# A change to a kernel

A Trainium2 kernel in Tile. Each change is traced through the code before it is run; then its result is given, and at the end why.

## The inputs

From the reference program:

~~~python
D_MODEL = 1024
BATCH = 1
SEQ = 512
DEPTH = 2
GRID_W = 64
CTX_LEN = 256
N_MIXERS = 2
N_HEADS = 16
HEAD_DIM = D_MODEL // N_HEADS
NA_KH = 8
NA_KW = 16
NA_QCB = NA_KW
NA_KCB = 2 * NA_KW
WA_KV_HEADS = 4
WA_GROUPS = N_HEADS // WA_KV_HEADS
WA_WINDOW = 128
WA_BLOCK = 128
D_FF = 2816
FFN_RES = 0.5
ROPE_BASE = 10000.0
N_MOD = 9
ALPHA = (2 * DEPTH) ** 0.25
BETA = (8 * DEPTH) ** -0.25
LN_EPS = 1e-5
NEG_INF = -1e30
N_NA_LAYERS = (DEPTH + 1) // 2
N_WA_LAYERS = DEPTH // 2
kernel_name = "hybrid_natten_swa_macaron_deepnorm"
_drawn_inputs = setup_inputs
def setup_inputs(seed: int = 0) -> dict:
    key = jax.random.key(seed)
    ks = jax.random.split(key, 16)
    f32 = jnp.float32
    dq = N_HEADS * HEAD_DIM
    dkv = WA_KV_HEADS * HEAD_DIM
    def nrm(k, shape, s):
        return jax.random.normal(k, shape, f32) * s
    return {
        "x": nrm(ks[0], (BATCH, SEQ, D_MODEL), 1.0),
        "c": nrm(ks[1], (BATCH, D_MODEL), 1.0),
        "ctx": nrm(ks[2], (BATCH, CTX_LEN, D_MODEL), 1.0),
        "c_ctx": nrm(ks[3], (D_MODEL,), 1.0),
        "w_mod": nrm(ks[4], (DEPTH, D_MODEL, N_MOD * D_MODEL), 0.5 * D_MODEL ** -0.5),
        "b_mod": nrm(ks[5], (DEPTH, N_MOD * D_MODEL), 0.02),
        "ln_g": 1.0 + nrm(ks[6], (DEPTH, 3, D_MODEL), 0.02),
        "ln_b": nrm(ks[7], (DEPTH, 3, D_MODEL), 0.02),
        "ffn_w_in": nrm(ks[8], (DEPTH, 2, D_MODEL, 2 * D_FF), D_MODEL ** -0.5),
        "ffn_w_out": nrm(ks[9], (DEPTH, 2, D_FF, D_MODEL), BETA * D_FF ** -0.5),
        "na_w_qkv": nrm(ks[10], (N_NA_LAYERS, D_MODEL, 3 * dq), D_MODEL ** -0.5),
        "na_w_o": nrm(ks[11], (N_NA_LAYERS, dq, D_MODEL), BETA * dq ** -0.5),
        "na_rpb": nrm(ks[12], (N_NA_LAYERS, N_HEADS, 2 * NA_KH - 1, 2 * NA_KW - 1), 0.1),
        "wa_w_qkv": nrm(ks[13], (N_WA_LAYERS, D_MODEL, dq + 2 * dkv), D_MODEL ** -0.5),
        "wa_w_o": nrm(ks[14], (N_WA_LAYERS, dq, D_MODEL), BETA * dq ** -0.5),
        "wa_sinks": nrm(ks[15], (N_WA_LAYERS, N_HEADS), 0.5),
    }
def setup_inputs(seed=0):
    import zlib
    import numpy as np
    out = dict(_drawn_inputs(seed))
    spreads = {}
    factors = {'ctx': 165.672, 'b_mod': 8.0, 'na_rpb': 58.878, 'wa_sinks': 178.929, 'c_ctx': 3.771}
    for name, (base, spread) in spreads.items():
        noise = np.random.default_rng([zlib.crc32(name.encode()), seed]).standard_normal(out[name].shape)
        drawn = base * np.exp(spread * noise) if base else spread * noise
        out[name] = __import__('jax').numpy.asarray(drawn.astype(out[name].dtype))
    for name, factor in factors.items():
        out[name] = (out[name] * factor).astype(out[name].dtype)
    return out
~~~

## The kernel

This version passes the check below. Parts that the changes do not touch are left out, as marked.

~~~python
import math
from contextlib import ExitStack
import concourse.bass as bass
import concourse.tile as tile
from concourse import mybir
from concourse._compat import with_exitstack
F32 = mybir.dt.float32
F32R = mybir.dt.float32r
BF16 = mybir.dt.bfloat16
I32 = mybir.dt.int32
AF = mybir.ActivationFunctionType
ALU = mybir.AluOpType
AX = mybir.AxisListType
PSUM = bass.MemoryType.PSUM
DRAM = bass.MemoryType.DRAM
P = 128
D = 1024
DT = D // P
NL = 512
NC = 256
NT = NL + NC
FF = 2816
NF = FF // P
NCH = NF // 2
EPS = 1e-5
ALPHA = 4.0 ** 0.25
BIG = 1e30
NH = 16
SLABS = 12
RING = 8
RAWS = 5
RW = 63
@with_exitstack
def hybrid_kernel(ctx: ExitStack, tc: tile.TileContext, h0, cc, crow, wmod, wmodt, bmod, lnp, wst,
                  rpbp, nmask, sinks, ropec, rmat, ident, wmask, out):
    nc = tc.nc
    cp = ctx.enter_context(tc.tile_pool(name="cp", bufs=1))
    rp = ctx.enter_context(tc.tile_pool(name="rp", bufs=1))
    wp = ctx.enter_context(tc.tile_pool(name="wp", bufs=1))
    tp = ctx.enter_context(tc.tile_pool(name="tp", bufs=1))
    pp = ctx.enter_context(tc.tile_pool(name="pp", bufs=1, space=PSUM))
    dp = ctx.enter_context(tc.tile_pool(name="dp", bufs=1, space=DRAM))
    banks = {"mm": 2, "s": 2, "c": 2, "t": 1, "o": 1}
    def bank(tag, nm):
        return pp.tile([P, 512], F32, tag=tag, name=nm, bufs=banks[tag])
    def t2(nm, tag="t2"):
        return tp.tile([P, 512], F32, tag=tag, name=nm, bufs={"t2": 6, "ln": 2, "sl": 2}[tag])
    c_sb = cp.tile([P, DT, 32], F32, name="c_sb")
    nc.sync.dma_start(c_sb[:], cc[:])
    idn = cp.tile([P, P], F32, name="idn")
    nc.scalar.dma_start(idn[:], ident[:])
    sel = cp.tile([P, 2], F32, name="sel")
    nc.vector.tensor_reduce(out=sel[:], in_=idn[:].rearrange("p (j s) -> p s j", j=4)[:, 0:2, :], axis=AX.X, op=ALU.add)
    bmod_sb = cp.tile([P, 2, 72], F32, name="bmod_sb")
    nc.scalar.dma_start(bmod_sb[:], bmod[:])
    lnp_sb = cp.tile([P, 2, 6, DT], F32, name="lnp_sb")
    nmask_sb = cp.tile([P, 3, 32], F32, name="nmask_sb")
    nsink = cp.tile([P, NH], F32, name="nsink")
    rm_sb = cp.tile([P, P], F32, name="rm_sb")
    onesd = cp.tile([P, P], F32, name="onesd")
    nc.vector.memset(onesd[:], 1.0 / D)
    zero = cp.tile([P, 4], F32, name="zero")
    nc.vector.memset(zero[:], 0.0)
    mod = [cp.tile([P, 72, 2], F32, name=f"mod{i}") for i in range(2)]
    nc.vector.memset(mod[1][:], 0.0)
    nc.scalar.activation(c_sb[:], c_sb[:], AF.Silu)
    z = [rp.tile([P, NT], F32, name=f"z{d}") for d in range(DT)]
    zl = [t[:, 0:NL] for t in z]
    zspare = rp.tile([P, NL], F32, name="zspare")
    uh = [rp.tile([P, NT], F32R, name=f"uh{d}") for d in range(DT)]
    ul = [rp.tile([P, NT], F32R, name=f"ul{d}") for d in range(DT)]
    def zt(d, c0, c1):
        return zl[d][:, c0:c1] if c1 <= NL else z[d][:, c0:c1]
    wpos, loaded = [0], [None]
    def flat_or_tiles(t, src):
        return t[:] if len(src.shape) == 2 else t[:].rearrange("p (k c) -> p k c", c=P)
    def raw_quarter(src, nm):
        raw = wp.tile([P, 512], F32, tag="wr", name=f"wr{nm}", bufs=RAWS)
        loaded[0] = nc.sync.dma_start(flat_or_tiles(raw, src), src)
        return raw
    def ring_pair(nm):
        return [wp.tile([P, 512], F32R, tag=f"w{x}", name=f"w{x}{nm}", bufs=RING) for x in "hl"]
    def split_w(hi, lo, src, mem=None, eng=nc.gpsimd, y=None):
        nc.scalar.copy(hi[:], src[:])
        if mem is None:
            x = eng.tensor_tensor(out=lo[:], in0=src[:], in1=hi[:].bitcast(F32), op=ALU.subtract)
            if eng is nc.vector:
                behind(x, y)
        else:
            nc.scalar.activation(lo[:], src[:], AF.Copy, scale=-1.0)
            nc.gpsimd.dma_start(flat_or_tiles(lo, mem), mem, accum_op=ALU.add)
    ph, phase_of = {}, [None, ExitStack()]
    def phase(x):
        if phase_of[0] != x:
            phase_of[1].close()
            ph.clear()
            phase_of[0] = x
            ph[x] = phase_of[1].enter_context(tc.tile_pool(name=f"ph{x}", bufs=1, reuse_waits="tile"))
    def wunit(slabs=False, again=None, adding=False):
        i = wpos[0] if again is None else again
        if again is None:
            wpos[0] += 1
        hs, ls = [], []
        for q in range(4):
            nm = f"{i}_{q}" + ("" if again is None else "b")
            mem = wst[i, :, q * 512:(q + 1) * 512]
            raw = raw_quarter(mem, nm)
            if slabs:
                hi, lo = [ph[slabs].tile([P, 512], F32R, tag="slab", name=f"w{x}{nm}", bufs={"S": SLABS, "L": 16}[slabs])
                          for x in "hl"]
            else:
                hi, lo = ring_pair(nm)
            split_w(hi, lo, raw, mem if adding else None)
            hs.append(hi)
            ls.append(lo)
        return hs, ls
    def kw(w, k, c0, c1):
        return [t[k // 2][:, k % 2 * 256 + c0:k % 2 * 256 + c1] for t in w]
    def rw(w, i, c0, c1):
        return [t[c0 // 256][:, i * 256 + c0 % 256:i * 256 + c0 % 256 + c1 - c0] for t in w]
    last_pe, agenda = [None], {}
    def at(point):
        for f in agenda.pop(point, ()):
            f()
    def mm3(ps, a, b, first, last):
        nc.tensor.matmul(ps, a[0], b[0], start=first, stop=False)
        nc.tensor.matmul(ps, a[0], b[1], start=False, stop=False)
        last_pe[0] = nc.tensor.matmul(ps, a[1], b[0], start=False, stop=last)
    def mmk(ps, w, m0, c0, c1, k0=0):
        for k in range(DT):
            kk = (k + k0) % DT
            mm3(ps, kw(w, kk, m0, m0 + P), [t[kk][:, c0:c1] for t in (uh, ul)], k == 0, k == DT - 1)
    def gemv(layer, ch, pieces, tag):
        nm = f"{layer}_{ch}"
        ps = bank(tag, f"gm{nm}")
        kt = 0
        for t in pieces:
            for j in range(t.shape[1]):
# ... lines 139 to 141 left out
                kt += 1
        ev = t2(f"gev{nm}")
        nc.scalar.copy(ev[:], ps[:])
        pt = bank(tag, f"gt{nm}")
        for j in range(4):
            nc.tensor.matmul(pt[:, 2 * j:2 * j + 2], ev[:, j * P:(j + 1) * P], sel[:], start=True, stop=True)
        for a in range(2):
            t = ch * 2 + 8 * a if ch < 4 else ch * 4 + 2 * a
            nc.vector.tensor_tensor(out=mod[layer][:, t:t + 2, :], in0=pt[:, 4 * a:4 * a + 4].rearrange("p (t s) -> p t s", s=2),
                                    in1=bmod_sb[:, layer, t:t + 2, None].broadcast_to([P, 2, 2]), op=ALU.add)
    bg, last, last_exp, wtq = [], [None], [None], [0]
    def gemv_dve(layer, *ranges):
        def products(t, half, cb, out, junk):
            wtq[0] += 1
            nm = f"wt{layer}_{t}_{half}"
            if phase_of[0] != "T":
                w = t2(nm)
            else:
                w = zspare if wtq[0] % 4 == 0 else t2(nm, "ln") if wtq[0] % 4 == 2 else \
                    ph["T"].tile([P, 512], F32, tag="wt", name=nm, bufs=2)
            nc.sync.dma_start(w[:], wmodt[layer, t, half])
            for st in sorted(out):
                x = nc.vector.tensor_tensor_reduce(out=junk[:], in0=w[:], in1=cb[st], scale=1.0, scalar=0.0,
                                                   op0=ALU.mult, op1=ALU.add, accum_out=out[st])
                behind(x, last[0])
                yield
        def rows_of_c(t0, half, streams):
            res = {}
            for st in streams:
                res[st] = t2(f"cr{layer}_{t0}_{half}_{st}")
                nc.sync.dma_start(res[st][:], crow[st, half:half + 1, :].broadcast_to([P, 512]))
            return res
        def steps():
            junk = t2(f"jk{layer}_{ranges[0][0]}", "ln")
            legs = [(r, half) for i, r in enumerate(ranges) for half in ((0, 1), (1, 0))[i % 2]]
            cb, now, ahead = {}, None, None
            for i, ((t0, t1, streams), half) in enumerate(legs):
                if i % 2 == 0:
                    acc = tp.tile([P, 48, 2, 2], F32, tag="gacc", name=f"ga{layer}_{t0}", bufs=1)[:, 0:t1 - t0]
                if half != now:
                    raws = ahead or rows_of_c(t0, half, streams)
                    now, cb, ahead = half, {}, None
                    for st in raws:
                        cb[st] = bank("ot"[st], f"cb{layer}_{t0}_{half}_{st}")[:]
                        behind(nc.scalar.activation(cb[st], raws[st][:], AF.Silu), last_exp[0])
                for t in range(t0, t1):
                    if t == t1 - 1 and i + 1 < len(legs) and legs[i + 1][1] != now:
                        ahead = rows_of_c(legs[i + 1][0][0], legs[i + 1][1], legs[i + 1][0][2])
                    yield from products(t, half, cb, {st: acc[:, t - t0, half, st:st + 1] for st in streams}, junk)
                if i % 2:
                    n = len(streams)
                    nc.vector.tensor_tensor(out=acc[:, :, 0, 0:n], in0=acc[:, :, 0, 0:n], in1=acc[:, :, 1, 0:n], op=ALU.add)
                    nc.vector.tensor_tensor(out=mod[layer][:, t0:t1, 0:n], in0=acc[:, :, 0, 0:n],
                                            in1=bmod_sb[:, layer, t0:t1, None].broadcast_to([P, t1 - t0, n]), op=ALU.add)
        bg.append((sum(2 * len(st) * (t1 - t0) for t0, t1, st in ranges), steps()))
    pace = [0.0, 0.0]
    def tick():
        pace[1] += pace[0]
        while bg and pace[1] >= 1:
            pace[1] -= 1
            if next(bg[0][1], "end") == "end":
                bg.pop(0)
    def mvec(layer, m):
        return mod[layer][:, m * 8:m * 8 + 8, :]
    def derive(layer, ln, mlayer, m, q=None):
        nm = f"{layer}_{ln}_{mlayer}_{m}_{q}"
        sl = slice(0, DT) if q is None else slice(q * 2, q * 2 + 2)
        n = sl.stop - sl.start
        sc = cp.tile([P, n, 2], F32, name=f"sc{nm}")
# ... lines 211 to 213 left out
        bi = cp.tile([P, n, 2], F32, name=f"bi{nm}")
# ... lines 215 to 219 left out
        ag = cp.tile([P, DT], F32, name=f"ag{nm}")
        ab = cp.tile([P, DT], F32, name=f"ab{nm}")
# ... lines 222 to 224 left out
    def gate(layer, m, w):
        gt = cp.tile([P, DT, 2], F32, name=f"gt{layer}_{m}")
        nc.vector.tensor_scalar(out=gt[:], in0=mvec(layer, m), scalar1=w, scalar2=None, op0=ALU.mult)
        return gt
    def rows(t):
        return t.rearrange("p (c r) -> p r c", r=8)
    def rowm(t):
        return t.rearrange("p (r c) -> p r c", c=64)
    def mod_out(nm, d, c0, c1, st, prm, rm=False, dd=None):
# ... lines 234 to 240 left out
        elif nm == "l0_1":
            uf = gp.tile([P, 256], F32, tag="gs", name=f"uf{nm}_{d}", bufs=6)
        elif n <= 256:
            uf = ph["S"].tile([P, 256], F32, tag="v", name=f"uf{nm}_{d}", bufs=9)
# ... lines 245 to 254 left out
        return hi, nc.vector.tensor_tensor(out=lo, in0=uv, in1=uo.bitcast(F32), op=ALU.subtract)
    def keep(d, c0, c1, prm, rm=False):
        zs = zt(d, c0, c1)
        if rm:
            room = zspare[:] if d == 0 else z[d - 1][:, 0:NL]
            nc.gpsimd.tensor_scalar(out=rowm(room), in0=rows(zs), scalar1=prm[2][:, d:d + 1], scalar2=prm[3][:, d:d + 1],
                                    op0=ALU.mult, op1=ALU.add)
            zl[d] = room
        elif prm[2] is None:
            nc.gpsimd.tensor_scalar(out=zs, in0=zs, scalar1=ALPHA, scalar2=0.0, op0=ALU.mult, op1=ALU.add)
        else:
            nc.gpsimd.tensor_scalar(out=zs, in0=zs, scalar1=prm[2][:, d:d + 1], scalar2=prm[3][:, d:d + 1],
                                    op0=ALU.mult, op1=ALU.add)
    def behind(x, y):
        if y is not None and x.ins.engine == y.ins.engine:
            tc.add_manual_dep(x.ins, y.ins.name, mybir.DependencyInfo(
                mybir.DependencyClass.NoSync, mybir.DependencyReason.DATA), reason="order")
    last_rstd, hold = [None], [None]
    def add(eng, out, a, b):
        behind(eng.tensor_tensor(out=out, in0=a, in1=b, op=ALU.add), hold[0])
    def rstd(nm, ve, n, room=None):
        y, t = [tp.tile([P, 4], F32, tag=x, name=f"{x}{nm}", bufs=2)[:, :n] for x in "yt"]
        t = t if room is None else room
        nc.vector.tensor_scalar(out=y.bitcast(I32), in0=ve.bitcast(I32), scalar1=-0.5, scalar2=float(0x5F3759DF),
                                op0=ALU.mult, op1=ALU.add)
        for _ in range(3):
            nc.vector.tensor_tensor(out=t, in0=ve, in1=y, op=ALU.mult)
            nc.vector.scalar_tensor_tensor(out=t, in0=t, scalar=-0.5, in1=y, op0=ALU.mult, op1=ALU.mult)
            last_rstd[0] = nc.vector.scalar_tensor_tensor(out=y, in0=t, scalar=1.5, in1=y, op0=ALU.add, op1=ALU.mult)
        return y
    def center(d, c0, c1, pm, made=None):
        zs = zt(d, c0, c1)
        x = nc.vector.tensor_tensor(out=zs, in0=zs, in1=pm, op=ALU.subtract)
        behind(x, hold[0])
        if made is not None:
            made.append(x)
        return zs
    def total(nm, n, src, split, part):
        accs = [t2(f"{nm}_{i}")[:, :n] for i in range(2)]
        a = src(0, accs[0])
# ... lines 295 to 304 left out
    def spread(nm, y, n, tag):
        pr = bank(tag, f"pr{nm}")
        for j in range(n // P):
            x = nc.tensor.matmul(pr[:, j * P:(j + 1) * P], y[:, j:j + 1].broadcast_to([P, P]), idn[:], start=True, stop=True)
            behind(x, last_pe[0])
        return pr[:, :n], x
    def layer_norm_pe(nm, c0, c1, tags, between):
        n = c1 - c0
        nj = n // P
        pm = bank(tags[0], f"pm{nm}")[:, :n]
        for d in range(DT):
            nc.tensor.matmul(pm, onesd[:], zt(d, c0, c1), start=d == 0, stop=d == DT - 1)
        pv, made = bank(tags[1], f"pv{nm}"), []
        nc.tensor.matmul(pv[:, :nj], idn[:], zero[:, :nj], start=True, stop=False)
        for d in range(DT):
            zs = center(d, c0, c1, pm, made)
            sq = t2(f"sq{nm}_{d}", "ln")[:, :n]
            nc.scalar.activation(sq, zs, AF.Square)
            for j in range(nj):
                nc.tensor.matmul(pv[:, j:j + 1], sq[:, j * P:(j + 1) * P], onesd[:, 0:1], start=False,
                                 stop=d == DT - 1 and j == nj - 1)
        between(made[-1])
        ve = tp.tile([P, 4], F32, tag="ve", name=f"ve{nm}", bufs=2)[:, :nj]
        nc.vector.tensor_scalar(out=ve, in0=pv[:, :nj], scalar1=EPS, scalar2=None, op0=ALU.add)
        pr, _ = spread(nm, rstd(nm, ve, nj), n, tags[2])
        def norm(d):
            return nc.vector.tensor_tensor(out=zt(d, c0, c1), in0=zt(d, c0, c1), in1=pr, op=ALU.mult)
        return norm
    prev_ln, kept = [None], []
    def layer_norm(nm, c0, c1, tag, pool=False):
        n = c1 - c0
        nj = n // P
        v = {}
        def sums():
            v["bk"] = bk = bank(tag, f"pm{nm}")
            v["part"] = bk[:, 256:256 + n] if n <= 256 else bank("t", f"pp{nm}")[:]
            v["acc"] = total(f"as{nm}", n, lambda d, acc: zt(d, c0, c1), 4, v["part"])
        def mean():
            v["pm"] = v["bk"][:, 0:n]
            behind(nc.tensor.matmul(v["pm"], onesd[:], v["acc"], start=True, stop=True), last_pe[0])
        def centers():
            zs = [center(d, c0, c1, v["pm"]) for d in range(DT)]
            def square(d, acc):
                sq = acc if acc is not None else t2(f"sq{nm}_{d}", "ln")[:, :n]
                nc.scalar.activation(sq, zs[d], AF.Square)
                return sq
            if not pool:
                v["acc"] = total(f"aq{nm}", n, square, 3, v["part"])
                return
            v["acc"] = acc = t2(f"aq{nm}")[:, :n]
            for d in range(DT):
                sq = t2(f"sq{nm}_{d}", "ln")[:, :n] if d else acc
                nc.gpsimd.tensor_tensor(out=sq, in0=zs[d], in1=zs[d], op=ALU.mult)
                if d:
                    nc.gpsimd.tensor_tensor(out=acc, in0=acc, in1=sq, op=ALU.add)
        def variance():
            pv = bank(tag, f"pv{nm}")
            for j in range(nj):
                x = nc.tensor.matmul(pv[:, j:j + 1], v["acc"][:, j * P:(j + 1) * P], onesd[:, 0:1], start=True, stop=True)
                behind(x, prev_ln[0])
                behind(x, last_pe[0])
            ve = pv[:, 8:8 + nj]
            nc.vector.tensor_scalar(out=ve, in0=pv[:, :nj], scalar1=EPS, scalar2=None, op0=ALU.add)
            v["y"] = rstd(nm, ve, nj, pv[:, 16:16 + nj])
        def spreading():
            v["pr"], prev_ln[0] = spread(nm, v["y"], n, tag)
        def norm(d):
            return nc.vector.tensor_tensor(out=zt(d, c0, c1), in0=zt(d, c0, c1), in1=v["pr"], op=ALU.mult)
        return [sums, mean, centers, variance, spreading], norm
    def mods(nm, norm, c0, c1, st, prm, rm):
        done = []
        for d in range(DT):
            x = norm(d)
            if d >= 2:
                behind(x, done[d - 2][0])
            if d >= 3:
                behind(x, done[d - 3][1])
            done.append(mod_out(nm, d, c0, c1, st, prm, rm))
    def accumulate(pd, d, c0, c1, st, gt):
        last[0] = nc.vector.scalar_tensor_tensor(out=zt(d, c0, c1), in0=pd, scalar=gt[:, d, st:st + 1], in1=zt(d, c0, c1),
                                       op0=ALU.mult, op1=ALU.add)
    def ffn(nm, groups, gt, mid, post, units=(), opened={}, head=None, apart=None):
        units = list(units)
        head = head or groups
        def unit(slabs=False):
            return units.pop(0) if units else wunit(slabs)
        def av(w, f, g, gh, gl, ps=None, k0=0):
            c0, c1, st = g
            n = c1 - c0
            if ps:
                pa, pv = ps
            else:
                pa = bank("mm", f"pa{nm}_{f}_{c0}")
                mmk(pa[:, :n], w, 0, c0, c1, k0)
                at(f"pa{nm}_{f}_{c0}")
                pv = bank("c", f"pv{nm}_{f}_{c0}")
                mmk(pv[:, :n], w, P, c0, c1, k0)
                at(f"pv{nm}_{f}_{c0}")
            sl = t2(f"sl{nm}_{f}_{c0}", "sl")
            nc.scalar.activation(sl[:, :n], pa[:, :n], AF.Silu)
            last[0] = nc.vector.tensor_tensor(out=pv[:, :n], in0=pv[:, :n], in1=sl[:, :n], op=ALU.mult)
            nc.scalar.copy(gh[:, c0:c1], pv[:, :n])
            evacuated[0] = nc.vector.tensor_tensor(out=gl[:, c0:c1], in0=pv[:, :n], in1=gh[:, c0:c1].bitcast(F32), op=ALU.subtract)
        turn = [0]
        def next_bank(nm):
            turn[0] += 1
            return bank(("mm", "s", "c")[turn[0] % 3], nm)
        def down(w, ci, gs, g, spread, tags="sst"):
            c0, c1, st = g
            for d in range(DT):
                pn = f"pd{nm}_{ci}_{c0}_{d}"
                pd = (next_bank(pn) if spread else bank(tags[d % 3], pn))[:, :c1 - c0]
                for i in range(2):
                    mm3(pd, rw(w, i, d * P, (d + 1) * P), [t[:, c0:c1] for t in gs[i]], i == 0, i == 1)
                accumulate(pd, d, c0, c1, st, gts[0])
                at(pn)
                if thin[0]:
                    tick()
        gts, thin = [], [False]
        nb = groups[-1][1] // 256
        n2 = nb * P
        def half(t, h):
            return t[:, 0:nb * 256].rearrange("p (a s b) -> p s a b", s=2, b=P)[:, h]
        def as_half(t):
            return t.rearrange("p (a b) -> p a b", b=P)
        ts = [[[None, None] for _ in range(4)] for _ in range(3)]
        paced, evacuated = nb == 3, [None]
        def op(eng, out, a, b, o):
            a, b = [half(y[0], y[1]).bitcast(F32) if isinstance(y, tuple) else as_half(y) for y in (a, b)]
            x = eng.tensor_tensor(out=as_half(out), in0=a, in1=b, op=o)
            if paced:
                behind(x, last[0])
        def save(saved):
            for j in range(4):
                for x, t in enumerate((uh, ul)):
                    nc.sync.dma_start(saved[x, j].rearrange("p (a b) -> p a b", b=P), half(t[j], 1).bitcast(F32))
        def sums(j):
            x1, x2 = [bank("s", f"x{nm}_{j}_{i}")[:, 0:n2] if paced else t2(f"x{nm}_{j}_{i}")[:, 0:n2] for i in range(2)]
            x3 = t2(f"x{nm}_{j}_2")[:, 0:n2]
            k = j + 4
            op(nc.vector, x1, (uh[j], 1), (uh[j], 0), ALU.subtract)
            op(nc.vector, x1, x1, (ul[j], 1), ALU.add)
            op(nc.vector, x1, x1, (ul[j], 0), ALU.subtract)
            op(nc.gpsimd, x3, (uh[k], 1), (uh[j], 1), ALU.subtract)
            op(nc.gpsimd, x3, x3, (ul[k], 1), ALU.add)
            op(nc.gpsimd, x3, x3, (ul[j], 1), ALU.subtract)
            op(nc.vector, x2, (uh[k], 1), x1, ALU.subtract)
            op(nc.vector, x2, x2, (ul[k], 1), ALU.add)
            for i, x in enumerate((x1, x2, x3)):
                hi, lo = [ph["T"].tile([P, 384], F32R, tag=f"T{i}{j}{y}", name=f"T{nm}_{i}_{j}{y}", bufs=1)[:, 0:n2] for y in "hl"]
                nc.scalar.copy(hi, x)
                y = nc.vector.tensor_tensor(out=lo, in0=x, in1=hi.bitcast(F32), op=ALU.subtract)
                if paced:
                    behind(y, last[0])
                ts[i][j] = [as_half(hi), as_half(lo)]
        def fourth():
            for j in range(4):
                x = t2(f"x{nm}_{j}_4")[:, 0:n2]
                k = j + 4
                for i, (a, b, o) in enumerate(((ts[1][j][0], half(uh[k], 0), ALU.subtract), (ts[1][j][1], half(ul[k], 0), ALU.subtract))):
                    y = x if i == 0 else t2(f"x{nm}_{j}_5")[:, 0:n2]
                    nc.gpsimd.tensor_tensor(out=as_half(y), in0=a.bitcast(F32), in1=b.bitcast(F32), op=o)
                behind(nc.vector.tensor_tensor(out=x, in0=x, in1=y, op=ALU.add), evacuated[0])
                nc.scalar.copy(half(uh[j], 1), as_half(x))
                nc.vector.tensor_tensor(out=half(ul[j], 1), in0=as_half(x), in1=half(uh[j], 1).bitcast(F32), op=ALU.subtract)
        def restore(saved):
            for j in range(4):
                for x, t in enumerate((uh, ul)):
                    nc.sync.dma_start(half(t[j], 1).bitcast(F32), saved[x, j].rearrange("p (a b) -> p a b", b=P))
        def quarters(u):
# ... lines 475 to 477 left out
            def tt(n, a, b, o):
                t = t2(f"S{u}_{n}")
                nc.gpsimd.tensor_tensor(out=t[:], in0=a[:], in1=b[:], op=o)
                return t
            def pair(n, src):
                hi, lo = ring_pair(f"{u}_{n}")
                split_w(hi, lo, src, eng=nc.vector if nb == 2 and n in ("a11", "a12", "a22", "s3") else nc.gpsimd,
                        y=evacuated[0])
                return hi, lo
# ... lines 487 to 493 left out
        def seven(un, u, gh, gl):
# ... lines 495 to 497 left out
            def product(n, b):
                ps = next_bank(f"p{n}{un}")
                for k in range(4):
                    mm3(as_half(ps[:, 0:n2]), [t[:, k * P:(k + 1) * P] for t in w[n]], b[k], k == 0, k == 3)
                return ps[:, 0:n2]
            def op(out, x, y, o=ALU.add):
                last[0] = nc.vector.tensor_tensor(out=out, in0=x, in1=y, op=o)
            def finish(v, x, h):
                op(v, v, x, ALU.mult)
                nc.scalar.copy(half(gh, h), as_half(v))
                op(half(gl, h), as_half(v), half(gh, h).bitcast(F32), ALU.subtract)
            sa, sb = [t2(f"y{un}_{i}", "sl")[:, 0:n2] for i in range(2)]
            va, vb = [ph["T"].tile([P, 384], F32, tag=f"y{i}", name=f"y{i}{un}", bufs=2 - i)[:, 0:n2] for i in range(2)]
# ... lines 511 to 516 left out
            tick()
            if mid is not None:
                bias_rows(1)
            op(vb, product(3, ts[0]), va)
# ... lines 521 to 529 left out
            x = product(6, x4)
            op(x, va, x, ALU.subtract)
            finish(x, sa, 0)
            tick()
        if mid is not None:
            mid()
        gts.append(gt())
        late_downs, js, saved = [], [], None
        s0 = 2
        weight = [1.2 if bg and opened else 0, 0] + [1.0] * (NCH - 1 - s0) + [1.5]
        each = sum(n + 1 for n, _ in bg) / (sum(weight) - 0.1)
        def g_tiles(ci, pool=None):
            pool, tag, n = (ph["L"], "lg", 4) if pool else (gp, "gs", 6)
            return [[pool.tile([P, NT], F32R, tag=tag, name=f"g{x}{nm}_{ci}_{i}", bufs=n) for x in "hl"] for i in range(2)]
        a, b = groups
        for ci in range(s0):
            if ci == 0 and apart:
                phase("S")
            if ci:
                phase("T")
                pace[0] = each * weight[ci] / 4
            if ci == s0 - 1:
                saved = dp.tile([2, 4, P, n2], F32, name=f"sv{nm}")
                save(saved)
                js = list(range(4))
                for _ in range(1 if paced else 4):
                    sums(js.pop(0))
            thin[0] = ci == 0 and weight[0] > 0
            if thin[0]:
                pace[0] = each * weight[0] / 20
            w = [unit("S" if i == 2 and ci == 0 and apart else False) for i in range(3)]
            gs = g_tiles(ci)
            def avs(*todo):
                for g, i in todo:
                    av(w[i], f"{ci}_{i}", g, *gs[i], opened.get((i, g)) if ci == 0 else None)
                    if thin[0] or ci:
                        tick()
                    if ci == s0 - 1 and js:
                        sums(js.pop(0))
            def dn(g):
                down(w[2], f"{ci}", gs, g, thin[0] or ci > 0, "sss" if apart else "sst")
            if ci == 0 and apart:
                for g in head:
                    avs((g, 0), (g, 1))
                    dn(g)
            else:
                avs(*([(g, i) for g in head for i in range(2)] if ci == 0 else [(a, 0), (b, 0), (a, 1), (b, 1)]))
                dn(a)
                dn(b)
            thin[0] = False
            if ci == s0 - 1:
                fourth()
            if mid is not None and ci == 1:
                bias_tables()
        for ci in range(s0, NCH - 1):
            pace[0] = each * weight[ci] / 14
            gs = g_tiles(ci)
            def lagging(ci=ci, gs=gs, u=wpos[0] + 2):
                w = wunit(again=u, adding=True)
                for g in ([(0, NL, 0)] if nb == 2 else groups):
                    down(w, f"{ci}", gs, g, True)
            for i in range(2):
                seven(f"{nm}_{ci}_{i}", wpos[0] + i, *gs[i])
                if mid is not None:
                    bias_rows(1)
                while i == 0 and late_downs:
                    late_downs.pop()()
            late_downs.append(lagging)
            wpos[0] += 3
# ... lines 599 to 601 left out
        wpos[0] += 3
        gl = g_tiles("l", True)
        thin[0] = bool(bg)
        pace[0] = each * weight[-1] / 10
        ws = [wunit(again=u)]
        av(ws[0], "l_0", a, *gl[0], None, 4)
        tick()
        wd = [wunit("L", again=u - 1)]
        down(wd[0], f"{NCH - 2}", gs, a, True)
        ws.append(wunit(again=u + 1))
        av(ws[1], "l_1", a, *gl[1], None, 4)
        tick()
        if thin[0]:
            pace[0] = 1
            while bg:
                tick()
        thin[0] = False
        wd.append(wunit("L", again=u + 2))
        down(wd[1], "l", gl, a, True)
        for i in range(2):
            av(ws[i], f"l_{i}", b, *gl[i], None, 4)
        post(0)
        down(wd[0], f"{NCH - 2}", gs, b, False, "sss")
        down(wd[1], "l", gl, b, False, "sss")
        post(1)
    def wo_pairs(nm, w, os, groups, gt, tags, base=0):
        for c0, c1, st in groups:
            for d in range(DT):
                pd = bank(tags[d % len(tags)], f"po{nm}_{c0}_{d}")[:, :c1 - c0]
                for i in range(2):
                    mm3(pd, rw(w, i, d * P, (d + 1) * P), [t[:, c0 - base:c1 - base] for t in os[i]], i == 0, i == 1)
                accumulate(pd, d, c0, c1, st, gt)
                at(f"po{nm}_{c0}_{d}")
    evq, trq = [0], [0]
    def evac(out, in_):
        evq[0] += 1
        if evq[0] % 2:
            nc.scalar.copy(out, in_)
        else:
            nc.vector.tensor_copy(out, in_)
    def slab(nm):
        return ph["S"].tile([P, NT], F32R, tag="slab", name=nm, bufs=SLABS)
    LOW, HIGH = slice(0, 64), slice(64, 128)
    def stack_q(q0, q1, c0, c1, src, scale):
        for q, hi, lo in ((q0, LOW, HIGH), (q1, HIGH, LOW)):
            nc.scalar.activation(q[hi, c0:c1], src[hi, :], AF.Copy, scale=scale)
            nc.vector.scalar_tensor_tensor(out=q[lo, c0:c1], in0=src[hi, :], scalar=scale, in1=q[hi, c0:c1].bitcast(F32),
                                           op0=ALU.mult, op1=ALU.subtract)
    def stack_k(k0, k1, kl0, kl1, c0, c1, src):
        for k, kl, own, other in ((k0, kl0, LOW, HIGH), (k1, kl1, HIGH, LOW)):
            nc.scalar.copy(k[own, c0:c1], src[own, :])
            nc.scalar.copy(k[other, c0:c1], src[own, :])
            nc.vector.tensor_tensor(out=kl[own, c0:c1], in0=src[own, :], in1=k[own, c0:c1].bitcast(F32), op=ALU.subtract)
            nc.scalar.copy(kl[other, c0:c1], kl[own, c0:c1].bitcast(F32))
    def scores(ps, q, k, kl, qc, kc):
        nc.tensor.matmul(ps, q[:, qc], k[:, kc], start=True, stop=False)
        nc.tensor.matmul(ps, q[:, qc], kl[:, kc], start=False, stop=True)
    def v_tiles(nm, w, js=range(NT // P), tags=("mm",)):
        res = []
        for j in js:
            ps = bank(tags[j % len(tags)], f"v{nm}_{j}")
            for k in range(DT):
                mm3(ps[:, :256], [t[k][:, j * P:(j + 1) * P] for t in (uh, ul)], kw(w, k, 0, 256), k == 0, k == DT - 1)
            at(f"v{nm}_{j}")
            vt = vtile(f"vt{nm}_{j}")
            evac(vt[:], ps[:, :256])
            res.append(vt)
        return res
    def vtile(nm):
        return ph["S"].tile([P, 256], F32, tag="v", name=nm, bufs=9)
    def transpose(nm, p, order, tags):
        trq[0] += 1
        pt = bank(tags[trq[0] % len(tags)], f"tp{nm}")
        for j, s in enumerate(order):
            nc.tensor.transpose(pt[:, j * P:(j + 1) * P], p[:, s * P:(s + 1) * P], idn[:])
        n = len(order) * P
        evac(p[:, :n], pt[:, :n])
        return p
    def pv_mm(po, terms):
        for i, t in enumerate(terms):
            for h in range(2):
                last_pe[0] = nc.tensor.matmul(po[64 * h:64 * h + 64, :], t[h][0], t[h][1], start=i == 0, stop=i == len(terms) - 1)
    def split_o(oh, ol, po):
        nc.scalar.copy(oh, po)
        nc.vector.tensor_tensor(out=ol, in0=po, in1=oh.bitcast(F32), op=ALU.subtract)
    def scale_p(p, r):
        nc.gpsimd.tensor_scalar(out=p, in0=p, scalar1=r, scalar2=0.0, op0=ALU.mult, op1=ALU.add)
    def small(tag, nm):
        return tp.tile([P, 2], F32, tag=tag, name=nm, bufs=4)
    xd = dp.tile([NH, 8, RW, 8], F32, name="xd")
    yd = dp.tile([NH, 8, 16, RW * 8], F32, name="yd")
    def constants():
        for t, src in ((lnp_sb, lnp), (nmask_sb, nmask), (rm_sb, rmat)):
            behind(nc.sync.dma_start(t[:], src[:]), loaded[0])
        nc.sync.dma_start(nsink[:], sinks[:].broadcast_to([P, NH]))
        nc.vector.tensor_scalar(out=nsink[:], in0=nsink[:], scalar1=-1.0, scalar2=None, op0=ALU.mult)
    def bias_tables():
        for r in range(8):
            behind(nc.sync.dma_start(xd[:, r], rpbp[:, :, 7 - r:15 - r]), loaded[0])
    heads = list(range(NH))
    def bias_rows(n):
        for _ in range(min(n, len(heads))):
            h = heads.pop(0)
            behind(nc.sync.dma_start(yd[h], xd[h].rearrange("r c e -> r (c e)")[:, None, :].broadcast_to([8, 16, RW * 8])),
                   loaded[0])
    KS = [0, 64, 192, 256]
    def na_mixer(gt):
# ... lines 709 to 713 left out
            def half(pr, c0, c1, again=None):
                if ws[pr] is None or again is not None:
                    ws[pr] = wunit(again=again)
                sl = qk[pr]
                tag = "c" if qd == 0 and pr else "mm"
                ps = bank(tag, f"pq{qd}_{pr}_{c0}")[:, :c1 - c0]
                mmk(ps, ws[pr], 0, c0, c1)
                at(f"pq{qd}_{pr}_{c0}")
                stack_q(*sl[0:2], c0, c1, ps, -0.125)
                ps = bank(tag, f"pk{qd}_{pr}_{c0}")[:, :c1 - c0]
                mmk(ps, ws[pr], P, c0, c1)
                at(f"pk{qd}_{pr}_{c0}")
                stack_k(*sl[2:6], c0, c1, ps)
# ... lines 727 to 730 left out
                vt = v_tiles(f"n{qd}", wv, range(4), ("mm", "c"))
                half(0, NL, NT, i0)
                half(1, NL, NT, i0 + 1)
                vt += v_tiles(f"n{qd}", wv, range(4, 6), ("mm", "c"))
# ... lines 735 to 746 left out
        def vcols(t, pr, h):
            return t[:, pr * 128 + h * 64:pr * 128 + h * 64 + 64]
        def lat(qd, pr, st, oh, ol, cbs=range(4)):
# ... lines 750 to 752 left out
            for h in range(2):
                hh = qd * 4 + pr * 2 + h
                nb = gp.tile([P, 3, 256], F32, tag="gs", name=f"nb{hh}_{cbs[0]}", bufs=6)
# ... lines 756 to 814 left out
        def o_tiles(qd):
            return [[gp.tile([P, NT], F32R, tag="gs", name=f"o{x}{qd}_{pr}", bufs=6) for x in "hl"] for pr in range(2)]
# ... lines 817 to 829 left out
        def wo2(i):
            wo_pairs(f"n2_{i}", w2, os, g3[i:i + 1], gt, ("c", "mm") if i == 0 else ("c",))
        def wo3(i):
            wo_pairs(f"n3_{i}", w3, room[i], g3[i:i + 1], gt, ("c", "mm") if i == 0 else ("c", "s"), g3[i][0])
        def lat3(i, pr):
            lat(3, pr, st, *room[i][pr], range(2 * i, 2 * i + 2))
        def c3(pr):
            cself(3, pr, st, *room[2][pr])
# ... lines 838 to 849 left out
    mkb = cp.tile([P, 2, P], BF16, name="mkb")
    idb = cp.tile([P, P], BF16, name="idb")
    nc.vector.tensor_copy(idb[:], idn[:])
    def wa_mixer(gt):
        phase("S")
        rc = []
        for i in range(2):
            t = gp.tile([P, NL], F32, tag="gs", name=f"rc{i}", bufs=6)
# ... lines 858 to 862 left out
        def rope(nm, ps, scale):
            qe = t2(f"qe{nm}")
            nc.scalar.activation(qe[:], ps[:], AF.Copy, scale=scale)
            pr = bank("mm", f"pr{nm}")
            nc.tensor.matmul(pr[:], rm_sb[:], qe[:], start=True, stop=True)
            sn = t2(f"sn{nm}")
            nc.vector.tensor_tensor(out=sn[:], in0=pr[:], in1=rc[1][:], op=ALU.mult)
            nc.gpsimd.tensor_tensor(out=qe[:], in0=qe[:], in1=rc[0][:], op=ALU.mult)
            nc.vector.tensor_tensor(out=sn[:], in0=qe[:], in1=sn[:], op=ALU.add)
            return sn
# ... lines 873 to 881 left out
        def proj(u):
            w = wunit()
            qs = []
            for i in range(2):
                ps = bank("mm", f"wq{u}_{i}")
                mmk(ps[:], w, i * P, 0, NL)
                at(f"wq{u}_{i}")
                sl = [slab(f"wq{u}_{i}_{x}") for x in range(2)]
                stack_q(*sl, 0, NL, rope(f"q{u}_{i}", ps, -0.125), 1.0)
                qs.append(sl)
            return qs
# ... lines 893 to 897 left out
        vt += v_tiles("w", wunit(again=iv), range(4, 6), ("mm", "c"))
        def attn(s, q, oh, ol, bs=range(4), tags=("t", "mm")):
            kp = s // 4
            k = ks[kp]
            hd = kp * 8 + s % 4
            po = bank("o", f"wo{s}_{bs[0]}")
            def sink(h):
                return nsink[:, hd + 4 * h:hd + 4 * h + 1]
# ... lines 906 to 963 left out
                def vcols(t, h):
                    return t[:, (kp * 2 + h) * 64:(kp * 2 + h + 1) * 64]
# ... lines 966 to 971 left out
        def o_tiles(u):
            return [[gp.tile([P, NT], F32R, tag="gs", name=f"wo{x}{u}_{i}", bufs=6) for x in "hl"] for i in range(2)]
# ... lines 974 to 981 left out
        for gi, g in enumerate(((0, 256, 0), (256, 512, 0))):
# ... lines 983 to 989 left out
    first, opened = [], []
    def open_av():
        for f in range(2):
            opened.append([(bank("mm", f"pa0a_{f}"), bank("c", f"pv0a_{f}"))] +
                          [(bank("s", "pa0a_b"), bank("s", "pv0a_b"))] * (f == 0))
    def step_av(q, f):
        for (c0, c1, _), ps in zip(g2, opened[f]):
            for i in range(2):
                for k in (2 * q, 2 * q + 1):
                    mm3(ps[i][:, :c1 - c0], kw(first[f], k, i * P, i * P + P), [t[k][:, c0:c1] for t in (uh, ul)],
                        k == 0, k == DT - 1)
    with tc.tile_pool(name="pre", bufs=1) as fp:
        open_av()
        for q in range(4):
            pieces = []
            for i in range(2):
                t = fp.tile([P, 4, 512], F32, tag="wm", name=f"wm0_{q}_{i}", bufs=7)
# ... lines 1007 to 1026 left out
    gp = ctx.enter_context(tc.tile_pool(name="gp", bufs=1))
    ctx.callback(lambda: phase_of[1].close())
    cur = {}
    def ln(key, gi, g, layer, l, mlayer, m, tag, rm=False, held=True, pool=False):
        c0, c1, st = g
        nm = f"{key}_{gi}"
        parts, norm = layer_norm(nm, c0, c1, tag, pool)
        rm = rm and c1 <= NL
        def part(p):
            hold[0] = last_rstd[0] if held else None
            p()
        def out():
            if key not in cur:
                cur[key] = derive(layer, l, mlayer, m)
            mods(nm, norm, c0, c1, st, cur[key], rm)
        def kept():
            for d in range(DT):
                keep(d, c0, c1, cur[key], rm)
        return [lambda p=p: part(p) for p in parts] + [out, kept]
    def plan(**points):
        for p, fs in points.items():
            agenda.setdefault(p, []).extend(fs)
    fin = []
    def final(gi):
        c0, c1, st = g1[gi]
        def write(gi, norm, x=None):
            c0, c1, st = g1[gi]
            for d in range(DT):
                behind(norm(d), x)
                ot = t2(f"ot{gi}_{d}", "ln" if d < 3 else "t2")[:, :c1 - c0]
                s1, s2 = lnp_sb[:, 0, 5, d:d + 1], lnp_sb[:, 1, 5, d:d + 1]
                if gi and d % 2:
                    nc.gpsimd.tensor_scalar(out=ot, in0=zt(d, c0, c1), scalar1=s1, scalar2=s2, op0=ALU.mult, op1=ALU.add)
                else:
                    nc.scalar.activation(ot, zt(d, c0, c1), AF.Identity, scale=s1, bias=s2)
                nc.sync.dma_start(out[:, d, c0:c1], ot)
        if gi:
            write(1, layer_norm_pe("fin_1", c0, c1, ("mm", "s", "mm"), lambda x: write(0, fin[0], x)))
        else:
            parts, norm = layer_norm("fin_0", c0, c1, "o")
            for p in parts:
                hold[0] = last_rstd[0]
                p()
            fin.append(norm)
    def late_gate():
        gemv_dve(0, (16, 24, (0, 1)), (40, 72, (0, 1)), (24, 40, (0, 1)))
        for _ in range(33):
            next(bg[0][1])
        bg[0] = (bg[0][0] - 33, bg[0][1])
        constants()
    def whole(x, head):
        return lambda gi: [f() for f in (x[:6] if gi == 0 else head)]
    l0 = [ln("l0", i, g, 0, 0, 0, 3, "o") for i, g in enumerate(g2)]
    l1 = [ln("l1", i, g, 0, 1, 0, 6, ("mm", "t", "o")[i], held=False, pool=i == 0) for i, g in enumerate(g3)]
    l2 = [ln("l2", i, g, 0, 2, 1, 0, "o") for i, g in enumerate(g2)]
    l3 = [ln("l3", i, g, 1, 0, 1, 3, "o", True) for i, g in enumerate(g2)]
    l4 = [ln("l4", i, g, 1, 1, 1, 6, ("mm", "o")[i], pool=i == 0) for i, g in enumerate(g1)]
    ffn("0a", g2, lambda: gate(0, 2, 0.5), late_gate, whole(l0[0], l0[1][:1]), first,
        {(f, g): ps for f in range(2) for g, ps in zip(g2, opened[f])})
    plan(pq0_0_0=l0[1][1:3], pk0_1_0=l0[1][3:4], vn0_1=l0[1][4:6] + l0[0][6:] + l0[1][6:])
    plan(pon3_0_0_7=l1[0][:1], o3_0_2=l1[0][1:2], o3_0_3=l1[0][2:3], pon2_1_256_7=l1[0][3:4], pon2_2_512_7=l1[0][4:5],
         o3_1_3=l1[0][5:], pon3_2_512_7=l1[2][:1], pon3_1_256_5=l1[2][1:3], pon3_1_256_7=l1[1][:1])
    na_mixer(gate(0, 5, 1.0))
    gemv_dve(1, (0, 24, (0, 1)))
    plan(pv0b_0_0_0=l1[1][1:2], pa0b_0_1_0=l1[1][2:3], pv0b_0_1_0=l1[2][3:4], pd0b_0_0_4=l1[2][4:], pd0b_0_0_7=l1[1][3:4],
         pa0b_0_0_512=l1[1][4:])
    ffn("0b", g2, lambda: gate(0, 8, 0.5), None, whole(l2[0], l2[1][:1]), head=[g3[0], g3[2], g3[1]], apart=True)
    gemv_dve(1, (24, 40, (0, 1)), (40, 72, (0,)))
    plan(pa1a_0_0_0=l2[0][6:], pa1a_0_1_0=l2[1][1:3], pd1a_0_0_1=l2[1][3:4], pd1a_0_0_4=l2[1][4:])
    ffn("1a", g2, lambda: gate(1, 2, 0.5), None, whole(l3[0], l3[1][:1]), apart=True)
    plan(vw_3=l3[1][1:3], wk1=l3[1][3:4], wq0_0=l3[1][4:6] + l3[0][6:] + l3[1][6:])
    plan(wo6_2=l4[0][:1], wo6_3=l4[0][1:2], wo7_2=l4[0][2:3], pow3_1_256_2=l4[0][3:4], pow3_1_256_6=l4[0][4:6],
         pow3_1_256_7=l4[1][:1])
    wa_mixer(gate(1, 5, 1.0))
    plan(pa1b_0_0_0=l4[0][6:], pv1b_0_0_0=l4[1][1:3], pd1b_0_0_3=l4[1][3:4], pd1b_0_0_7=l4[1][4:])
    ffn("1b", g1, lambda: gate(1, 8, 0.5), None, final, apart=True)
    assert not agenda, list(agenda)
def _tokens(a):
    return a.T.reshape(DT, P, -1).transpose(1, 0, 2)
def _k_unit(w):
    return w.reshape(DT, P, 256).transpose(1, 0, 2).reshape(P, 2048)
def _r_unit(w):
    return w.reshape(2, P, 4, 256).transpose(1, 2, 0, 3).reshape(P, 2048)
# ... lines 1110 to 1127 left out
    def ffn_units(i, j):
        for ci in range(NCH):
            for q in (2 * ci, 2 * ci + 1):
                units.append(_k_unit(np.concatenate([ffn_w_in[i, j][:, q * P:(q + 1) * P],
                                                     ffn_w_in[i, j][:, FF + q * P:FF + (q + 1) * P]], 1)))
            units.append(_r_unit(ffn_w_out[i, j][2 * ci * P:2 * (ci + 1) * P]))
# ... lines 1134 to 1190 left out
_NAMES = ["h0", "cc", "crow", "wmod", "wmodt", "bmod", "lnp", "wst", "rpbp", "nmask", "sinks", "ropec", "rmat", "ident", "wmask"]
def kernel(**inputs):
# ... lines 1193 to 1200 left out
    for name in _NAMES:
        a = _np.ascontiguousarray(lay[name])
        arrays[f"in_{name}_dram"] = a
        args.append(nc.dram_tensor(f"in_{name}_dram", a.shape, _mybir.dt.from_np(a.dtype), kind="ExternalInput").ap())
    args.append(nc.dram_tensor("out_0_dram", (P, DT, NL), F32, kind="ExternalOutput").ap())
# ... lines 1206 to 1210 left out
~~~

## The check

Each version is built for the chip and then run in the instruction-level simulator with its race detector on. The run must end, and the outputs must be finite and agree with the reference within bounds. A version can fail by a data race, a semaphore race, a deadlock, NaN or inf, wrong values, a read of memory that it has not written, or a refusal by the build. The simulator fills memory that was never written with NaN and refuses most reads of bytes that still belong to an earlier tile. Tile gives a tile its slot at its first write; tiles of one tag take their slots in the order in which the code first writes them, while other ready work may be reordered; a deadlock over slots is found when the kernel is built. The race detector takes semaphore waits and drains, with what follows from them, as order. Queue order serves between TensorE's matmuls and transposes, except in the row-tile case below; on another engine it does not order a compute instruction's write after an earlier compute instruction's read, whatever the distance. It also counts as data races, when nothing orders them, two engines on one PSUM bank and 32-partition quadrant, reads included; two matmuls from different row tiles of one tiling mode into one bank and quadrant; and two Pool instructions in which different Q7 cores both read or both write the same 16 partitions, the cores being counted from each operand's start partition. A wait on an engine's compute instruction covers its earlier compute instructions. Most reads of SBUF or PSUM bytes last written under another tensor's name are refused, padding included.

## Change 1, to the kernel above

~~~diff
--- before.py
+++ after.py
@@ -119,6 +119,9 @@
     def rw(w, i, c0, c1):
         return [t[c0 // 256][:, i * 256 + c0 % 256:i * 256 + c0 % 256 + c1 - c0] for t in w]
     last_pe, agenda = [None], {}
+    def plan(more=(), **points):
+        for p, fs in list(points.items()) + list(dict(more).items()):
+            agenda.setdefault(p, []).extend(fs)
     def at(point):
         for f in agenda.pop(point, ()):
             f()
@@ -438,18 +441,20 @@
             for j in range(4):
                 for x, t in enumerate((uh, ul)):
                     nc.sync.dma_start(saved[x, j].rearrange("p (a b) -> p a b", b=P), half(t[j], 1).bitcast(F32))
-        def sums(j):
-            x1, x2 = [bank("s", f"x{nm}_{j}_{i}")[:, 0:n2] if paced else t2(f"x{nm}_{j}_{i}")[:, 0:n2] for i in range(2)]
+        def sums(j, pool=False):
+            x1, x2 = [bank("s", f"x{nm}_{j}_{i}")[:, 0:n2] if paced and not pool else t2(f"x{nm}_{j}_{i}")[:, 0:n2]
+                      for i in range(2)]
+            eng = nc.gpsimd if pool else nc.vector
             x3 = t2(f"x{nm}_{j}_2")[:, 0:n2]
             k = j + 4
-            op(nc.vector, x1, (uh[j], 1), (uh[j], 0), ALU.subtract)
-            op(nc.vector, x1, x1, (ul[j], 1), ALU.add)
-            op(nc.vector, x1, x1, (ul[j], 0), ALU.subtract)
+            op(eng, x1, (uh[j], 1), (uh[j], 0), ALU.subtract)
+            op(eng, x1, x1, (ul[j], 1), ALU.add)
+            op(eng, x1, x1, (ul[j], 0), ALU.subtract)
             op(nc.gpsimd, x3, (uh[k], 1), (uh[j], 1), ALU.subtract)
             op(nc.gpsimd, x3, x3, (ul[k], 1), ALU.add)
             op(nc.gpsimd, x3, x3, (ul[j], 1), ALU.subtract)
-            op(nc.vector, x2, (uh[k], 1), x1, ALU.subtract)
-            op(nc.vector, x2, x2, (ul[k], 1), ALU.add)
+            op(eng, x2, (uh[k], 1), x1, ALU.subtract)
+            op(eng, x2, x2, (ul[k], 1), ALU.add)
             for i, x in enumerate((x1, x2, x3)):
                 hi, lo = [ph["T"].tile([P, 384], F32R, tag=f"T{i}{j}{y}", name=f"T{nm}_{i}_{j}{y}", bufs=1)[:, 0:n2] for y in "hl"]
                 nc.scalar.copy(hi, x)
@@ -536,12 +541,13 @@
         gts.append(gt())
         late_downs, js, saved = [], [], None
         s0 = 2
-        weight = [1.2 if bg and opened else 0, 0] + [1.0] * (NCH - 1 - s0) + [1.5]
+        weight = [0, 0] + [1.0] * (NCH - 1 - s0) + [1.5]
         each = sum(n + 1 for n, _ in bg) / (sum(weight) - 0.1)
-        def g_tiles(ci, pool=None):
+        def g_tiles(ci, pool=None, which=(0, 1)):
             pool, tag, n = (ph["L"], "lg", 4) if pool else (gp, "gs", 6)
-            return [[pool.tile([P, NT], F32R, tag=tag, name=f"g{x}{nm}_{ci}_{i}", bufs=n) for x in "hl"] for i in range(2)]
+            return [[pool.tile([P, NT], F32R, tag=tag, name=f"g{x}{nm}_{ci}_{i}", bufs=n) for x in "hl"] for i in which]
         a, b = groups
+        first_downs = []
         for ci in range(s0):
             if ci == 0 and apart:
                 phase("S")
@@ -552,31 +558,36 @@
                 saved = dp.tile([2, 4, P, n2], F32, name=f"sv{nm}")
                 save(saved)
                 js = list(range(4))
-                for _ in range(1 if paced else 4):
-                    sums(js.pop(0))
-            thin[0] = ci == 0 and weight[0] > 0
-            if thin[0]:
-                pace[0] = each * weight[0] / 20
-            w = [unit("S" if i == 2 and ci == 0 and apart else False) for i in range(3)]
-            gs = g_tiles(ci)
+                for _ in range(2 if opened else 1 if paced else 4):
+                    sums(js.pop(0), bool(opened))
+            w = [unit("S" if i == 2 and ci == 0 and apart else False) for i in range(1 if first_downs else 3)]
+            gs = g_tiles(ci, which=(0,) if first_downs else (0, 1))
             def avs(*todo):
                 for g, i in todo:
                     av(w[i], f"{ci}_{i}", g, *gs[i], opened.get((i, g)) if ci == 0 else None)
-                    if thin[0] or ci:
+                    if ci:
                         tick()
                     if ci == s0 - 1 and js:
                         sums(js.pop(0))
-            def dn(g):
-                down(w[2], f"{ci}", gs, g, thin[0] or ci > 0, "sss" if apart else "sst")
+            def dn(g, ci=ci, w=w, gs=gs):
+                down(w[2], f"{ci}", gs, g, ci > 0 or not apart, "sss")
             if ci == 0 and apart:
                 for g in head:
                     avs((g, 0), (g, 1))
                     dn(g)
+            elif ci == 0:
+                avs(*[(g, i) for g in head for i in range(2)])
+                first_downs.append(dn)
             else:
-                avs(*([(g, i) for g in head for i in range(2)] if ci == 0 else [(a, 0), (b, 0), (a, 1), (b, 1)]))
+                avs((a, 0), (b, 0))
+                for f in first_downs:
+                    f(a)
+                    f(b)
+                    w += [unit(), unit()]
+                    gs += g_tiles(ci, which=(1,))
+                avs((a, 1), (b, 1))
                 dn(a)
                 dn(b)
-            thin[0] = False
             if ci == s0 - 1:
                 fourth()
             if mid is not None and ci == 1:
@@ -618,12 +629,16 @@
         thin[0] = False
         wd.append(wunit("L", again=u + 2))
         down(wd[1], "l", gl, a, True)
-        for i in range(2):
-            av(ws[i], f"l_{i}", b, *gl[i], None, 4)
-        post(0)
-        down(wd[0], f"{NCH - 2}", gs, b, False, "sss")
-        down(wd[1], "l", gl, b, False, "sss")
-        post(1)
+        parts = post(0)
+        av(ws[0], "l_0", b, *gl[0], None, 4)
+        for f in parts[:3]:
+            f()
+        av(ws[1], "l_1", b, *gl[1], None, 4)
+        plan({f"pd{nm}_{NCH - 2}_{b[0]}_7": parts[3:4], f"pd{nm}_l_{b[0]}_4": parts[4:]})
+        down(wd[0], f"{NCH - 2}", gs, b, True)
+        down(wd[1], "l", gl, b, True)
+        for f in post(1):
+            f()
     def wo_pairs(nm, w, os, groups, gt, tags, base=0):
         for c0, c1, st in groups:
             for d in range(DT):
@@ -1043,9 +1058,6 @@
             for d in range(DT):
                 keep(d, c0, c1, cur[key], rm)
         return [lambda p=p: part(p) for p in parts] + [out, kept]
-    def plan(**points):
-        for p, fs in points.items():
-            agenda.setdefault(p, []).extend(fs)
     fin = []
     def final(gi):
         c0, c1, st = g1[gi]
@@ -1061,13 +1073,13 @@
                     nc.scalar.activation(ot, zt(d, c0, c1), AF.Identity, scale=s1, bias=s2)
                 nc.sync.dma_start(out[:, d, c0:c1], ot)
         if gi:
-            write(1, layer_norm_pe("fin_1", c0, c1, ("mm", "s", "mm"), lambda x: write(0, fin[0], x)))
-        else:
-            parts, norm = layer_norm("fin_0", c0, c1, "o")
-            for p in parts:
-                hold[0] = last_rstd[0]
-                p()
-            fin.append(norm)
+            return [lambda: write(1, layer_norm_pe("fin_1", c0, c1, ("mm", "s", "mm"), lambda x: write(0, fin[0], x)))]
+        parts, norm = layer_norm("fin_0", c0, c1, "o")
+        fin.append(norm)
+        def part(p):
+            hold[0] = last_rstd[0]
+            p()
+        return [lambda p=p: part(p) for p in parts]
     def late_gate():
         gemv_dve(0, (16, 24, (0, 1)), (40, 72, (0, 1)), (24, 40, (0, 1)))
         for _ in range(33):
@@ -1075,7 +1087,7 @@
         bg[0] = (bg[0][0] - 33, bg[0][1])
         constants()
     def whole(x, head):
-        return lambda gi: [f() for f in (x[:6] if gi == 0 else head)]
+        return lambda gi: x[:6] if gi == 0 else head
     l0 = [ln("l0", i, g, 0, 0, 0, 3, "o") for i, g in enumerate(g2)]
     l1 = [ln("l1", i, g, 0, 1, 0, 6, ("mm", "t", "o")[i], held=False, pool=i == 0) for i, g in enumerate(g3)]
     l2 = [ln("l2", i, g, 0, 2, 1, 0, "o") for i, g in enumerate(g2)]
~~~

### Trace

1. The hunks in order.
 - `plan` moves up beside `at` and gains `more`. It touches only the Python dict `agenda`.
 - `sums` gains `pool`: x1 and x2 then come from tag "t2", and six ops move to GpSimd.
 - `weight[0]` becomes 0, and `g_tiles` gains `which`.
 - The ci=0 and ci=1 trips: for "0a" the first downs are deferred into ci=1. Ring tags wh/wl (8 each), "gs" (6) and banks mm/s/c are touched.
 - The tail: the parts of `post(0)` are spread over the b half, whose downs use `next_bank` in place of "sss".
 - `final` and `whole` return lists of closures.

2. Does `plan` still work for its old callers? `plan(pq0_0_0=...)` leaves `more=()`, and `dict(())` is empty. `agenda` is assigned on the line above, and the new call in `ffn` passes a dict positionally. This closes.

3. `sums(j, True)`. It runs only where `bool(opened)` holds, which is "0a"; the other calls keep the default `{}`. There nb = 768//256 = 3, n2 = 384, paced true. Could GpSimd meet PSUM, which the Trainium skill's PSUM page forbids? The condition `paced and not pool` sends x1 and x2 to `t2`, which is SBUF, and uh/ul are SBUF. All operands start at partition 0, so each Q7 core keeps its own 16 partitions. x1 is written by the first op before the in-place adds read it. `behind(x, last[0])` drops out because `last[0]` is a Vector instruction and the engines differ.

4. Slots of "t2" for two early sums: three tiles each, six in all, against 6 buffers. Is another t2 tile held open by the background gemv? `late_gate` takes 33 steps. Leg 0 (16,24 half 0) has 8·2 = 16, leg 1 (half 1) has 16, and step 33 is the first product of leg 2, also half 1. `ahead` is fetched only where `legs[i + 1][1] != now`, which held at the end of leg 0 and was consumed by the Silu of leg 1. So no rows tile is waiting, and the product tiles are read by instructions already in the code. All six can be freed. The later sums (j=2, 3) have `pool` false and take two "s" banks and one t2 each.

5. The remaining sums. `js` starts [0,1,2,3]; 0 and 1 go early, 2 after av (a,0), 3 after av (b,0). All four are in `ts` before `fourth()`, which reads `ts[1][j]`, and before `seven`. The halves of uh that `fourth` overwrites are last read by `avs((a, 1), (b, 1))`, earlier in the code. This closes.

6. Weight ring in "0a". Units 0 and 1 fill 8 pairs. Unit 2 takes the slots of unit 0, whose readers all ran in `step_av`, since (a,0) and (b,0) are both opened. At ci=1, unit 3 takes unit 1's slots; the last reader of unit 1 is the `mmk` of (b,1), earlier. Then `avs((a, 0), (b, 0))` reads unit 3, `f(a); f(b)` read unit 2, and `w += [unit(), unit()]` writes 4 and 5 into the slots of units 2 and 3. Every needed release lies earlier in the code. The numbering 2,3,4,5 is still the order of `wpos`.

7. Does the deferred `dn` bind the right lists? `def dn(g, ci=ci, w=w, gs=gs)` freezes the trip-0 lists: w[2] is unit 2 and `ci` is 0. At ci=1 new lists are built; `w +=` and `gs +=` extend them in place, so this trip's `dn`, bound to the same objects, sees w[2] = unit 5 and gs of length 2. `avs` sees the extended names too.

8. "gs" slots: trip 0 takes 4, trip 1 first takes 2, which makes 6. The last 2 are made after `f(b)`, when the trip-0 tiles have had their last read. Had all four been written before the downs, they would have blocked; `which=(0,)` prevents that. For the "apart" calls `first_downs` is empty, so three units and four tiles as before, with the downs of trip 0 already done.

9. Banks of the deferred downs: `ci > 0 or not apart` is true, so mm, s, c in turn. The gemv holds "o" and "t" through `cb`; neither is requested. The opened pairs in mm, c and s are freed by trip 0's avs before any down asks. This closes.

10. Pacing. With weight[0] = 0 no step runs in trips 0 and 1 (`pace[0]` is 0). Remaining 191 steps: each = 192/(9.5 − 0.1), about 20.4, so about 163 in the eight trips ci=2 to 9. The rest fall into the tail and `while bg: tick()`. Does `derive(0, 0, 0, 3)`, which reads mod 24 to 40, come after? The flush precedes `post(0)`, so mod is complete. `gate(0, 2, 0.5)` reads 16 to 24, written by the 33rd step. The row switch after 63 steps and that after 159 both fall in trips with phase T; at most two rows tiles are held by `ahead`, leaving four t2.

11. Tail keys. NCH−2 = 9, and b[0] is 512, or 256 for "1b". Planned: `pd0a_9_512_7` and `pd0a_l_512_4`. `down(wd[0], "9", gs, b, True)` and `down(wd[1], "l", gl, b, True)` produce exactly these names after `accumulate`, so `assert not agenda` is met. Earlier calls with "9" and "l" used a, with c0 = 0.

12. Tail order. `parts[:3]` is sums, mean, centers, run after both a downs have updated z. `parts[3:4]` is variance, `parts[4:]` spreading and, for `whole`, out; `final` has five parts, so only spreading. Nothing is dropped or run twice, since `parts[:3]`, `parts[3:4]` and `parts[4:]` split the list; `fin.append(norm)` only stores a closure, whose `v["pr"]` is set before `write(0, ...)` calls it.

13. Bank "o" (one buffer): pm is read by `centers`, then pv by `rstd`, then pr by the norms; each successor comes later in the code. "t" holds the partial of the 512-wide sums until `centers`. The interleaved av uses mm and c, the downs mm, s, c, so nothing written between waits for "o" or "t". `post(1)`'s sums take "o" after out has read pr. In "1b" pr stays until `write(0, ...)`, while `layer_norm_pe` uses mm, s, mm.

14. SBUF in the tail: the squared accumulators stay in t2 until variance; the av between uses only "sl" and the downs use none. Out writes uh/ul columns of group a, while av on b reads columns 512:768 and precedes it. The internals of `mod_out` and `total` are left out; their calls keep the same arguments and the same phase. The `behind` edges point to earlier instructions only, so they close no cycle as long as each slot's release lies earlier in the code too.

15. Weighing. Every changed order keeps writer before reader and release before reuse, and GpSimd stays off PSUM. The riskiest new access is the deferred down of trip 0, reading unit 2 and the trip-0 g tiles amid trip 1; the frozen defaults of `dn` and the late `w += [unit(), unit()]` close it. No fault was found, so the forecast is a pass, with residual doubt from the left-out lines.

Verdict before the run: it passes the check (chance of passing: 88 in 100).

### Result

The version passed the check.

## Why change 1 passed

A near version deadlocked:

~~~text
DeadlockException: Deadlock detected!
Tile wt0_46_1_1656 (needed by I-1657, InstDMACopy from kernel.py::165) is waiting for a slot of tag 'wt' of pool 'phT' (bufs=2); all of that tag's slots are held by wt0_42_1_1498, wt0_44_1_1553.
Tile wt0_45_1_1574 (needed by I-1575, InstDMACopy from kernel.py::165) is waiting for a slot of tag 'ln' of pool 'tp' (bufs=2); all of that tag's slots are held by jk0_16_513, wt0_41_1_1480.
Tile pd0a_0_0_2_962 (needed by I-963, InstMatmult from kernel.py::129) is waiting for a slot of tag 't' of pool 'pp' (bufs=1); all of that tag's slots are held by cb0_16_1_1_561.
[cut]
~~~

From that version to this one:

~~~diff
--- before.py
+++ after.py
@@ -571,5 +571,5 @@
                         sums(js.pop(0))
             def dn(g, ci=ci, w=w, gs=gs):
-                down(w[2], f"{ci}", gs, g, ci > 0, "sss" if apart else "sst")
+                down(w[2], f"{ci}", gs, g, ci > 0 or not apart, "sss")
             if ci == 0 and apart:
                 for g in head:
~~~

The easiest break was the PSUM bank of the deferred first downs of "0a". While `late_gate` holds the c rows in banks "o" and "t" (`cb[st] = bank("ot"[st], ...)`), those downs must not ask for "t". The changed `dn` passes `ci > 0 or not apart`. The frozen `ci` is 0, but "0a" is not `apart`, so `next_bank` cycles "mm", "s", "c".

The old kernel was protected by `thin[0] or ci > 0`, with weight 1.2 making `thin[0]` true. The change removes that weight. The near version kept `ci > 0` and `"sst"`, so at d=2 the tag was "t".

The message says this: `pd0a_0_0_2_962` waits for the one slot of "t", held by `cb0_16_1_1_561`. That tile is read by half-1 products up to t=71, and its reads from t=40 on come later in the code. Those products are queued by `behind(x, last[0])` after Vector work that follows the blocked down, so the slot likely never frees. The "wt" and "ln" waits are likely the same products piling up. That "t" has one slot, and which tile holds it, comes from the code and the message; the rule is that a slot is released only after its tile's last access, read or write.

On a chip. No chip run of this version is shown, and a pass in the simulator leaves that open.

The trace in hindsight. Step 9 decided it: it named the banks of the deferred downs and the gemv's hold on "o" and "t".

Step 8 is false in "`which=(0,)` prevents that". A slot is given at first write, and the i=1 tiles are first written in `avs((a, 1), (b, 1))`, after `f(a)` and `f(b)`; that order protects, whatever `which` is.

Step 4 is false in "the product tiles are read by instructions already in the code" and in "All six can be freed". Step 33 is only the `st` = 0 product of t=40. Its tile `wt0_40_1` lies in tag "t2", because phase T has not begun, and its `st` = 1 reader is step 34, which comes after trips 0 and 1. One of the six slots is therefore held there, and the early sums share five; the tiles of the first of them are released by instructions earlier in the code than the second.

Step 1 miscounts in "six ops move to GpSimd": the diff gives `eng` to five, three on x1 and two on x2.

The recounted numbers hold: 224 − 33 = 191 steps, 192/9.4 ≈ 20.4, switches after 63 and 159.

Step 10's "about 163" rests on ticks partly left out in `seven`; step 6 on left-out lines that fill `first`; step 14 on `mod_out` and `total`. The pass settles these doubts for the simulator.

To carry over. When work is moved across a flag that chose its PSUM tags, re-evaluate the tag expression with the frozen arguments, and check it against single-buffer banks that a background generator holds across that span.
